# A change to a kernel

A Trainium2 kernel in Tile for eight cores. Each change is traced through the code before it is run; then its result is given, and at the end why.

## The inputs

From the reference program:

~~~python
D_MODEL = 2048
BATCH = 1
SEQ = 256
DEPTH = 1
CTX_LEN = 256
GRID_W = 64
RW_HEAD = 64
RW_WIDTH = D_MODEL // 2
RW_HEADS = RW_WIDTH // RW_HEAD
DECAY_LORA = 64
AAA_LORA = 64
CONV_W = 3
GN_EPS = 64e-5
MLA_HEADS = 8
QK_NOPE = 128
QK_ROPE = 64
QK_DIM = QK_NOPE + QK_ROPE
V_HEAD = 128
MLA_WIDTH = MLA_HEADS * V_HEAD
Q_LORA = 512
KV_LORA = 256
ROPE_BASE = 10000.0
Q_BLOCK = 128
EPS = 1e-6
IN_WIDTHS = (3 * RW_WIDTH,
             RW_WIDTH,
             2 * DECAY_LORA,
             2 * AAA_LORA,
             Q_LORA,
             KV_LORA,
             QK_ROPE,
             MLA_WIDTH,
             2 * D_MODEL)
IN_WIDTH = sum(IN_WIDTHS)
kernel_name = "hybrid_rwkv7_mla_prefix_dit_block"
f32 = jnp.float32
_drawn_inputs = setup_float32
def setup_float32(seed: int = 0) -> dict:
    key = jax.random.key(0)
    ks = iter(jax.random.split(key, 32))
    nrm = lambda shape, s: jax.random.normal(next(ks), shape, f32) * s
    D = D_MODEL
    conv_centre = jnp.array([0.0, 1.0, 0.0], f32)[None, :, None]
    return {
        "x": nrm((BATCH, SEQ, D), 1.0),
        "c": nrm((BATCH, D), 1.0),
        "ctx": nrm((BATCH, CTX_LEN, D), 1.0),
        "c_ctx": nrm((D,), 1.0),
        "norm_w": 1.0 + nrm((DEPTH, D), 0.05),
        "w_mod": nrm((DEPTH, D, 3 * D), 0.5 * D ** -0.5),
        "b_mod": nrm((DEPTH, 3 * D), 0.01),
        "w_in": nrm((DEPTH, D, IN_WIDTH), D ** -0.5),
        "conv_rkv": conv_centre + nrm((DEPTH, CONV_W, 3 * RW_WIDTH), 0.2),
        "w0": jax.random.uniform(next(ks), (DEPTH, 2, RW_WIDTH), f32, -4.0, 1.0),
        "w_decay_up": nrm((DEPTH, 2, DECAY_LORA, RW_WIDTH), 0.1 * DECAY_LORA ** -0.5),
        "a0": nrm((DEPTH, 2, RW_WIDTH), 0.5),
        "w_a_up": nrm((DEPTH, 2, AAA_LORA, RW_WIDTH), 0.5 * AAA_LORA ** -0.5),
        "k_k": 0.85 + nrm((DEPTH, RW_WIDTH), 0.05),
        "k_a": 1.0 + nrm((DEPTH, RW_WIDTH), 0.05),
        "r_k": nrm((DEPTH, RW_HEADS, RW_HEAD), 0.1),
        "ln_x_w": 1.0 + nrm((DEPTH, RW_WIDTH), 0.05),
        "ln_x_b": nrm((DEPTH, RW_WIDTH), 0.01),
        "q_norm_w": 1.0 + nrm((DEPTH, Q_LORA), 0.05),
        "w_uq": nrm((DEPTH, Q_LORA, MLA_HEADS * QK_DIM), Q_LORA ** -0.5),
        "kv_norm_w": 1.0 + nrm((DEPTH, KV_LORA), 0.05),
        "w_ukv": nrm((DEPTH, KV_LORA, MLA_HEADS * (QK_NOPE + V_HEAD)), KV_LORA ** -0.5),
        "q_gain": 1.0 + nrm((DEPTH, QK_DIM), 0.05),
        "k_gain": 1.0 + nrm((DEPTH, QK_DIM), 0.05),
        "w_branch_rwkv": nrm((DEPTH, RW_WIDTH, D), RW_WIDTH ** -0.5),
        "w_branch_mla": nrm((DEPTH, MLA_WIDTH, D), MLA_WIDTH ** -0.5),
        "w_out": nrm((DEPTH, D, D), D ** -0.5),
    }
def setup_float32(seed=0):
    import zlib
    import numpy as np
    out = dict(_drawn_inputs(seed))
    spreads = {}
    factors = {'c_ctx': 2.721,
     'norm_w': 3.056,
     'b_mod': 6.903,
     'w_decay_up': 64.0,
     'k_k': 200.0,
     'k_a': 5.99,
     'ln_x_w': 189.801,
     'ln_x_b': 200.0,
     'q_norm_w': 33.243,
     'w_uq': 6.361,
     'kv_norm_w': 34.882,
     'q_gain': 34.015,
     'k_gain': 34.458}
    for name, (base, spread) in spreads.items():
        noise = np.random.default_rng([zlib.crc32(name.encode()), seed]).standard_normal(out[name].shape)
        drawn = base * np.exp(spread * noise) if base else spread * noise
        out[name] = __import__('jax').numpy.asarray(drawn.astype(out[name].dtype))
    for name, factor in factors.items():
        out[name] = (out[name] * factor).astype(out[name].dtype)
    return out
def setup_inputs():
    return {k: jnp.asarray(v).astype(jnp.bfloat16) for k, v in setup_float32(0).items()}
~~~

## The kernel

This version passes the check below. Parts that the changes do not touch are left out, as marked.

~~~python
import numpy as np
import ml_dtypes
import concourse.bass as bass
import concourse.tile as tile
from concourse import mybir
ALL = ("core_a", "core_b", "hbm")
DUMP = None
def input_shard_spec():
    return {
        "w0": (None, None, ALL),
        "w_decay_up": (None, None, None, ALL),
        "a0": (None, None, ALL),
        "w_a_up": (None, None, None, ALL),
        "k_k": (None, ALL),
        "k_a": (None, ALL),
        "r_k": (None, ALL, None),
        "ln_x_w": (None, ALL),
        "ln_x_b": (None, ALL),
        "w_uq": (None, None, ALL),
        "w_ukv": (None, None, ALL),
        "w_branch_rwkv": (None, None, ALL),
        "w_branch_mla": (None, None, ALL),
        "w_out": (None, None, ALL),
    }
def _consts():
    i = np.arange(128)
    same = (i[:, None] // 32) == (i[None, :] // 32)
# ... lines 28 to 30 left out
    gt = same & (i[:, None] > i[None, :])
    ident = np.eye(128)
    head = (i[:, None] // 64) == (i[None, :] // 64)
    ipk = (i[:, None] % 32) == np.arange(32)[None, :]
    i64 = (i[:, None] % 64) == np.arange(64)[None, :]
    b2 = (i[:, None] // 64) == np.arange(2)[None, :]
    cols = [ident, le, lt, ge, gt, head, ipk, i64, b2, np.ones((128, 2)), ident - head / 64.0, b2 / 64.0]
    bf = np.concatenate([c.astype(np.float32) for c in cols], 1).astype(ml_dtypes.bfloat16)
    masks = np.zeros((128, 5, 2, 32), np.uint8)
    t = (i % 32)[:, None]
    s = np.arange(32)[None, :]
    for l in range(5):
# ... lines 43 to 45 left out
        masks[:, l, 1] = blk & ((t // b) % 2 == 0) & ((s // b) % 2 == 1)
    f32c = ident.astype(np.float32)
    tok = np.arange(256)
    inv = np.power(10000.0, -np.arange(0, 32, 2, dtype=np.float32) / 32)
# ... lines 50 to 55 left out
def kernel(tc, ins, outs):
    nc = tc.nc
    bf = mybir.dt.bfloat16
    f32 = mybir.dt.float32
    i32 = mybir.dt.int32
    AF = mybir.ActivationFunctionType
    OP = mybir.AluOpType
    V, A, G, T = nc.vector, nc.scalar, nc.gpsimd, nc.tensor
    SP = nc.sync
    GROUPS = [list(range(8))]
    pid = nc.partition_id()
    cb_np, cm_np, cf_np, rope_np = _consts()
    def dump(ap, name):
        if DUMP is not None:
            DUMP(tc, ap, name)
    def rsqrt(pool, out, v, n, name, iters=2, eng=None):
        y = pool.tile([128, n], f32, name=name + "_y")
        t = pool.tile([128, n], f32, name=name + "_t")
# ... lines 74 to 86 left out
    def broadcast(dst, src, stream):
        with tc.collective(replica_groups=GROUPS, shared_outs=[dst], sems=1, stream=stream) as cc:
            (recv,) = cc.sems
            inc = cc.remote_dma_broadcast_einops(dst, src, remote_sem=recv, repeat="R p f -> S p R f")
            cc.wait_inc(recv, inc, acquire=[dst])
    def after(inst, other, sync=True):
        tc.add_manual_dep(
            inst.ins, other.ins.name,
            mybir.DependencyInfo(
                mybir.DependencyClass.Sync if sync else mybir.DependencyClass.NoSync, mybir.DependencyReason.DATA
            ),
            reason="order",
        )
    cpool = tc.tile_pool(name="const", bufs=1)
    wpool = tc.tile_pool(name="wts", bufs=1)
    mpool = tc.tile_pool(name="main", bufs=1)
    pspool = tc.tile_pool(name="ps", bufs=1, space=bass.MemoryType.PSUM)
    ET = mybir.EngineType
    manual = tc.manual_schedule(engines={ET.PE, ET.DVE, ET.Activation})
    with cpool as cp, wpool as wp, mpool as mp, pspool as pp, manual:
        def ps(shape, dt=f32, tag="rw"):
            return pp.tile(shape, dt, tag=tag, bufs={"rw": 2, "rd": 2, "pj": 2, "ml": 2}[tag], name=tag)
# ... lines 109 to 111 left out
        rowsA = mp.tile([32, 128], bf, name="rowsA")
        A.dma_start(out=rowsA[0:16, :], in_=ins["c"][0].rearrange("(r f) -> r f", f=128))
        A.dma_start(out=rowsA[16:32, :], in_=ins["c_ctx"][:].rearrange("(r f) -> r f", f=128))
        cb = cp.tile([128, cb_np.shape[1]], bf, name="cb")
        cbt = nc.inline_tensor(cb_np, name="cbt")
        A.dma_start(out=cb[:], in_=cbt[:, :])
        cf = cp.tile([128, 128], f32, name="cf")
        A.dma_start(out=cf[:], in_=nc.inline_tensor(cf_np, name="cft")[:, :])
        identf = cf[:]
        ident, LE, LT, GE, GT, HB = [cb[:, i * 128:(i + 1) * 128] for i in range(6)]
        Ipk, I64, B2 = cb[:, 768:800], cb[:, 800:864], cb[:, 864:866]
        ONES = cb[:, 866:867]
        HC, B264 = cb[:, 868:996], cb[:, 996:998]
        early = tc.tile_pool(name="early", bufs=1)
        ep = early.__enter__()
        wm = ep.tile([128, 16, 2, 256], bf, name="wm")
        xs = ep.tile([128, 4, 2048], bf, name="xs")
        xsq = ep.tile([128, 2048], bf, name="xsq")
        xT = ep.tile([128, 16, 512], f32, name="xT")
        for b in range(4):
            src = ins["x"][0] if b < 2 else ins["ctx"][0]
            SP.dma_start(out=xs[:, b, :], in_=src[(b % 2) * 128:(b % 2) * 128 + 128, :])
        for k4 in range(4):
            for j in range(2):
                SP.dma_start(
                    out=wm[:, 4 * k4:4 * k4 + 4, j, :],
                    in_=w_mod[:, 4 * k4:4 * k4 + 4, bass.ds(pid * 256 + 2048 * j, 256)],
                )
        rowsN = mp.tile([29, 128], bf, name="rowsN")
        for j in range(2):
            G.dma_start(
                out=rowsN[25 + 2 * j:27 + 2 * j, :],
                in_=bm[bass.ds(pid * 256 + 2048 * j, 256)].rearrange("(r f) -> r f", f=128),
            )
        G.dma_start(out=rowsN[9:25, :], in_=ins["norm_w"][0].rearrange("(r f) -> r f", f=128))
        cvw = ins["conv_rkv"][0]
        for t in range(3):
            G.dma_start(out=rowsN[3 * t:3 * t + 3, :], in_=cvw[:, bass.ds(pid * 128 + 1024 * t, 128)])
        ones = cp.tile([128, 128], bf, name="ones")
        G.memset(ones[:], 1.0)
        w0row = mp.tile([128, 2, 128], bf, name="w0row")
        wdu = wp.tile([128, 2, 128], bf, name="wdu")
        wau = wp.tile([128, 2, 128], bf, name="wau")
        epsg = cp.tile([128, 1], f32, name="epsg")
        G.memset(epsg[:], 64e-5)
        G.memset(w0row[:], 0.0)
        G.memset(wdu[:], 0.0)
        G.memset(wau[:], 0.0)
        DTb = cp.tile([128, 2, 8, 128], bf, name="DTb")
        D = cp.tile([128, 2, 8, 32], bf, name="D")
        rowsB = mp.tile([13, 128], bf, name="rowsB")
        SP.dma_start(out=rowsB[0:1, :], in_=ins["k_k"][:, :])
        SP.dma_start(out=rowsB[1:2, :], in_=ins["k_a"][:, :])
        SP.dma_start(out=rowsB[2:3, :], in_=ins["r_k"][0].rearrange("h n -> (h n)").unsqueeze(0))
        SP.dma_start(out=rowsB[3:4, :], in_=ins["ln_x_w"][:, :])
        SP.dma_start(out=rowsB[4:5, :], in_=ins["ln_x_b"][:, :])
        SP.dma_start(out=rowsB[5:7, :], in_=ins["a0"][0])
        SP.dma_start(out=rowsB[7:11, :], in_=ins["q_norm_w"][0].rearrange("(r f) -> r f", f=128))
        SP.dma_start(out=rowsB[11:13, :], in_=ins["kv_norm_w"][0].rearrange("(r f) -> r f", f=128))
        SP.dma_start(out=w0row[0:1, :, :], in_=ins["w0"][:, :, :])
        G.memset(DTb[:], 0.0)
        for d in range(2):
            G.tensor_copy(D[:, d], Ipk.unsqueeze(1).to_broadcast([128, 8, 32]))
        strict = cp.tile([128, 2, 128], bf, name="strict")
        incl = cp.tile([128, 2, 128], bf, name="incl")
        G.tensor_copy(strict[:, 0, :], LT)
        G.tensor_copy(strict[:, 1, :], GT)
        G.tensor_copy(incl[:, 0, :], LE)
        G.tensor_copy(incl[:, 1, :], GE)
        def wload(name, n, off, step, gate=None, tag=None, parts=2, free=0):
            t = wp.tile([128, 16, n], bf, name=name, tag=tag or name)
            m = 16 // parts
            for hf in range(parts):
                i = SP.dma_start(
                    out=t[:, m * hf:m * hf + m, :],
                    in_=w_in[:, m * hf:m * hf + m, bass.ds(pid * step + off, n)] if step
                    else w_in[:, m * hf:m * hf + m, off:off + n],
                )
                if gate is not None and hf >= free:
                    after(i, gate)
            return t
        pr = ps([128, 32], bf, "ml")
        T.transpose(pr[:], rowsA[:], cb[0:32, 0:32])
        colA = mp.tile([128, 32], f32, name="colA")
        V.tensor_copy(colA[:], pr[:])
        thc = mp.tile([128, 32], f32, name="thc")
        A.activation(thc[:], colA[:], AF.Tanh, scale=0.5)
        V.tensor_scalar(thc[:], thc[:], 0.5, 0.5, OP.mult, OP.add)
        sc = mp.tile([128, 16, 2], bf, name="sc")
        V.tensor_tensor(
            sc[:].rearrange("p k c -> p c k"), thc[:].rearrange("p (c k) -> p c k", c=2),
            colA[:].rearrange("p (c k) -> p c k", c=2), OP.mult,
        )
        ss = mp.tile([128, 4], f32, name="ss")
        rs = mp.tile([128, 4], f32, name="rs")
        xsq2 = ep.tile([128, 2048], bf, name="xsq2")
        for b in (0, 2, 3):
            A.activation(xsq[:], xs[:, b, :], AF.Square, accum_out=ss[:, b:b + 1])
        V.tensor_tensor_reduce(xsq2[:], xs[:, 1, :], xs[:, 1, :], 1.0, 0.0, OP.mult, OP.add, accum_out=ss[:, 1:2])
        nlast = {}
        def newton(st):
            v = ss[:, 2 * st:2 * st + 2]
            V.tensor_scalar(v, v, 1.0 / 2048, 1e-6, OP.mult, OP.add)
            nlast[st] = rsqrt(mp, rs[:, 2 * st:2 * st + 2], v, 2, f"rx{st}", eng=G if st else V)
        def rsbc(st):
            prb = ps([128, 256], f32, "ml")
            for b2 in range(2):
                T.matmul(
                    prb[:, b2 * 128:b2 * 128 + 128], rs[:, 2 * st + b2:2 * st + b2 + 1].to_broadcast([128, 128]),
                    identf, start=True, stop=True,
                )
            rsb = ep.tile([128, 256], f32, name=f"rsb{st}")
            V.tensor_copy(rsb[:], prb[:])
            return rsb
        pts = {}
        def xtrans(b, gs=(0, 1)):
            for g in gs:
                pt = ps([128, 8, 128], bf, ("rw", "rd", "pj", "rw")[b])
                for k in range(8):
                    kt = 8 * g + k
                    T.transpose(pt[:, k, :], xs[:, b, kt * 128:kt * 128 + 128], ident)
                pts[b, g] = pt
        def xevac(b, g, rsb):
            dst = xT[:, 8 * g:8 * g + 8, b * 128:b * 128 + 128]
            b2 = b % 2
            rb = rsb[:, b2 * 128:b2 * 128 + 128].unsqueeze(1).to_broadcast([128, 8, 128])
            if b2 and g:
                xr = ep.tile([128, 8, 128], bf, tag="xr", bufs=1, name="xr")
                A.copy(xr[:], pts[b, g][:])
                after(G.tensor_tensor(dst, xr[:], rb, OP.mult), nlast[1], sync=False)
            else:
                V.tensor_tensor(dst, pts[b, g][:], rb, OP.mult)
        pmod = ps([128, 4, 2], f32, "ml")
        def modmm(k4):
            for kt in range(4 * k4, 4 * k4 + 4):
                for j in range(4):
                    T.matmul(
                        pmod[:, j, :], wm[:, kt, j // 2, (j % 2) * 128:(j % 2) * 128 + 128], sc[:, kt, :],
                        start=kt == 0 and j == 0, stop=kt == 15 and j == 3,
                    )
        xtrans(0)
        xtrans(1)
        newton(0)
        xtrans(2)
        rsb0 = rsbc(0)
        xevac(0, 0, rsb0)
        newton(1)
        xevac(0, 1, rsb0)
        xevac(1, 1, rsb0)
        xevac(1, 0, rsb0)
        modmm(0)
        xtrans(3, (0,))
        modmm(1)
        xtrans(3, (1,))
        rsb1 = rsbc(1)
        xevac(2, 0, rsb1)
        xevac(3, 1, rsb1)
        modmm(2)
        prn = ps([128, 29], bf, "ml")
        T.transpose(prn[:], rowsN[:], cb[0:29, 0:29])
        colN = mp.tile([128, 29], f32, name="colN")
        V.tensor_copy(colN[:], prn[:])
        dconv = wp.tile([128, 9, 128], bf, name="dconv")
        for j in range(9):
            A.activation(dconv[:, j, :], ident, AF.Copy, scale=colN[:, j:j + 1])
        modmm(3)
        modv = mp.tile([128, 8], f32, name="modv")
        lastm = V.tensor_tensor(
            modv[:].rearrange("p (j c) -> p j c", c=2), pmod[:],
            colN[:, 25:29].unsqueeze(2).to_broadcast([128, 4, 2]), OP.add,
        )
        modA = mp.tile([128, 8, 8], f32, name="modA")
        broadcast(modA[:], modv[:], "mod")
        pwarm = ps([128, 512], f32, "ml")
        for _ in range(8):
            T.matmul(pwarm[:], ident, xs[:, 0, 0:512], start=True, stop=True)
        w_lo = wload("w_lo", 128, 4096, 128, lastm, parts=4, free=2)
        w_k = wload("w_k", 128, 1024, 128, lastm)
        for d in range(2):
            after(SP.dma_start(out=wdu[64 * d:64 * d + 64, d, :], in_=ins["w_decay_up"][0, d]), lastm)
            after(SP.dma_start(out=wau[64 * d:64 * d + 64, d, :], in_=ins["w_a_up"][0, d]), lastm)
        hT = mp.tile([128, 16, 512], bf, name="hT", tag="hT")
        xevac(2, 1, rsb1)
        xevac(3, 0, rsb1)
        mav = modA[:].rearrange("p r (j c) -> p r j c", c=2)
        g1 = mp.tile([128, 2, 16], f32, name="g1")
        sh = mp.tile([128, 2, 16], f32, name="sh")
        for c in range(2):
            V.scalar_tensor_tensor(
                g1[:, c, :].rearrange("p (r b) -> p r b", b=2), mav[:, :, 2:4, c], 1.0,
                colN[:, 9:25].rearrange("p (r b) -> p r b", b=2), OP.add, OP.mult,
            )
            V.tensor_copy(sh[:, c, :].rearrange("p (r b) -> p r b", b=2), mav[:, :, 0:2, c])
        def modulate(c, kts=range(16)):
            for kt in kts:
                h = hT[:, kt, 256 * c:256 * c + 256]
                hi = xT[:, kt, 256 * c:256 * c + 256]
                e = ("VAGVVAGVAVGVAVAV", "VAGVVAGVAVGAVGAV")[c][kt]
                if e == "A":
                    A.activation(h, hi, AF.Identity, bias=sh[:, c, kt:kt + 1], scale=g1[:, c, kt:kt + 1])
                else:
                    (G if e == "G" else V).tensor_scalar(
                        h, hi, g1[:, c, kt:kt + 1], sh[:, c, kt:kt + 1], OP.mult, OP.add
                    )
        modulate(0)
        pr2 = ps([128, 13], bf, "ml")
        T.transpose(pr2[:], rowsB[:], cb[0:13, 0:13])
        colB = mp.tile([128, 13], f32, name="colB")
        V.tensor_copy(colB[:], pr2[:])
        kk_c, ka_c, rk_c, lnw_c, lnb_c = [colB[:, i:i + 1] for i in range(5)]
        modulate(1)
        early.__exit__(None, None, None)
        late = tc.tile_pool(name="late", bufs=1, reuse_waits="tile")
        lp = late.__enter__()
        def proj(dst, w, c, kts=range(16)):
            cs = slice(256 * c, 256 * c + 256)
            for kt in kts:
                T.matmul(dst[:, cs], w[:, kt, :], hT[:, kt, cs], start=kt == 0, stop=kt == 15)
        lo = mp.tile([128, 512], bf, name="lo")
        loA = mp.tile([128, 8, 512], bf, name="loA", tag="loA")
        pl = ps([128, 512], f32, "rw")
        puk = ps([128, 512], f32, "rd")
        puv = ps([128, 512], f32, "pj")
        proj(pl, w_lo, 0)
        V.tensor_copy(lo[:, 0:256], pl[:, 0:256])
        broadcast(loA[:, :, 0:256], lo[:, 0:256], "lorx")
        proj(pl, w_lo, 1)
        lastlo = A.copy(lo[:, 256:512], pl[:, 256:512])
        broadcast(loA[:, :, 256:512], lo[:, 256:512], "lorc")
        w_v = wload("w_v", 128, 2048, 128, lastlo)
        wuq = wp.tile([128, 4, 192], bf, name="wuq")
        wukv = wp.tile([128, 2, 256], bf, name="wukv")
        after(SP.dma_start(out=wuq[:], in_=ins["w_uq"][0].rearrange("(kt p) n -> p kt n", p=128)), lastlo)
        after(SP.dma_start(out=wukv[:], in_=ins["w_ukv"][0].rearrange("(kt p) n -> p kt n", p=128)), lastlo)
        cm = cp.tile([128, 5, 2, 32], mybir.dt.uint8, name="cm")
        after(SP.dma_start(
            out=cm[:].rearrange("p a b c -> p (a b c)"), in_=nc.inline_tensor(cm_np, name="cmt")[:, :]
        ), lastlo)
        w_r = wload("w_r", 128, 0, 128, lastlo)
        w_kr = wload("w_kr", 64, 5120, 0, lastlo)
        gains = mp.tile([128, 2, 192], bf, name="gains")
        after(SP.dma_start(out=gains[:, 0, :], in_=ins["q_gain"][0].partition_broadcast(128)), lastlo)
        after(SP.dma_start(out=gains[:, 1, :], in_=ins["k_gain"][0].partition_broadcast(128)), lastlo)
        rope = cp.tile([128, 2, 2, 64], f32, name="rope")
        after(SP.dma_start(
            out=rope[:].rearrange("p a b c -> p (a b c)"), in_=nc.inline_tensor(rope_np, name="ropet")[:, :]
        ), lastlo)
        w_zr = wload("w_zr", 128, 3072, 128, lastlo)
        gb = mp.tile([128, 256], bf, name="gb")
        after(SP.dma_start(out=gb[:], in_=bm[bass.ds(pid * 256 + 4096, 256)].partition_broadcast(128)), lastlo)
        w_zm = wload("w_zm", 128, 5184, 128, lastlo, tag="w_v")
        w_gm = wload("w_gm", 256, 8256, 256, lastlo)
        w_gr = wload("w_gr", 256, 6208, 256, lastlo)
        wbm = wp.tile([128, 8, 256], bf, name="wbm", tag="w_lo")
        after(SP.dma_start(out=wbm[:], in_=ins["w_branch_mla"][0].rearrange("(kt p) n -> p kt n", p=128)), lastlo)
        wbr = wp.tile([128, 8, 256], bf, name="wbr", tag="w_k")
        after(SP.dma_start(out=wbr[:], in_=ins["w_branch_rwkv"][0].rearrange("(kt p) n -> p kt n", p=128)), lastlo)
        wo = wp.tile([128, 16, 256], bf, name="wo")
        after(SP.dma_start(out=wo[:], in_=ins["w_out"][0].rearrange("(kt p) n -> p kt n", p=128)), lastlo)
        wg = wp.tile([128, 16, 256], bf, name="wg")
        after(SP.dma_start(out=wg[:], in_=w_mod[:, :, bass.ds(pid * 256 + 4096, 256)]), lastlo)
        xres = mp.tile([128, 2, 256], bf, name="xres")
        after(SP.dma_start(
            out=xres[:], in_=ins["x"][0].rearrange("(b p) n -> p b n", p=128)[:, :, bass.ds(pid * 256, 256)]
        ), lastlo)
        a0h = mp.tile([128, 2], f32, name="a0h")
        G.tensor_scalar(a0h[:], colB[:, 5:7], 0.5, None, OP.mult)
        kah = mp.tile([128, 2], f32, name="kah")
        G.tensor_scalar(kah[:, 0:1], ka_c, 0.5, None, OP.mult)
        G.tensor_scalar(kah[:, 1:2], ka_c, -0.5, 1.0, OP.mult, OP.add)
        wuq2 = wp.tile([128, 2, 4, 192], bf, name="wuq2")
        wukv2 = wp.tile([128, 2, 2, 256], bf, name="wukv2")
        wsplit = [(wuq, wuq2, 4, 7), (wukv, wukv2, 2, 11)]
        for w, w2, n, c0 in wsplit:
            for k in range(n):
                G.tensor_scalar(w2[:, 0, k, :], w[:, k, :], colB[:, c0 + k:c0 + k + 1], None, OP.mult)
        def f_wl():
            for w, w2, n, c0 in wsplit:
                for k in range(n):
                    V.scalar_tensor_tensor(
                        w2[:, 1, k, :], w[:, k, :], colB[:, c0 + k:c0 + k + 1], w2[:, 0, k, :],
                        OP.mult, OP.subtract,
                    )
        f_wl()
        ubs = {}
        def evac_u(pu, S, name):
            ub = mp.tile([128, S, 260], bf, name=name + "_u")
            G.memset(ub[:, :, 0:2], 0.0)
            G.memset(ub[:, :, 258:260], 0.0)
            A.copy(ub[:, :, 2:258], pu.rearrange("p (s t) -> p s t", s=S))
            ubs[name] = ub
        def conv(t, S, name, tag):
            pc = ps([128, S, 256], f32, tag)
            for j in range(3):
                T.matmul(pc[:], dconv[:, 3 * t + j, :], ubs[name][:, :, 1 + j:257 + j], start=j == 0, stop=j == 2)
            return pc[:].rearrange("p s t -> p (s t)")
        proj(puk, w_k, 0)
        proj(puk, w_k, 1)
        evac_u(puk[:], 2, "k")
        kT = lp.tile([128, 512], bf, name="kT", tag="kT")
        kx = lp.tile([128, 512], bf, name="kx", tag="kx")
        ksq = lp.tile([128, 512], bf, name="ksq", tag="ksq")
        kkn = lp.tile([128, 512], bf, name="kkn")
        twd = lp.tile([128, 512], bf, name="twd", tag="twd")
        lw = lp.tile([128, 4, 2, 128], bf, name="lw", tag="lw")
        kss = mp.tile([128, 8], f32, name="kss")
        krs = mp.tile([128, 8], f32, name="krs")
        krb = mp.tile([128, 8, 64], bf, name="krb")
        lsq = lp.tile([128, 6, 512], bf, name="lsq", tag="lsq")
# ... lines 421 to 423 left out
        for d in range(2):
            pa = ps([128, 512], f32, "rd")
            T.matmul(pa[:], wau[:, d, :], loA[:, 1, :], start=True, stop=True)
            tha = lp.tile([128, 512], bf, tag="tha", bufs=2, name="tha")
            thas.append((pa, tha))
        pkf = conv(1, 2, "k", "rw")
        A.activation(ksq[:], pkf, AF.Square, scale=kk_c)
        V.tensor_scalar(kx[:], pkf, kk_c, None, OP.mult)
        V.tensor_copy(kT[:], pkf)
        pws = []
        for hb in range(2):
            pw = ps([128, 2, 256], f32, "ml" if hb else "rw")
            for b2 in range(2):
                b = 2 * hb + b2
                T.matmul(
                    pw[:, b2, :], twd[:, b * 128:b * 128 + 128], wdu[:].rearrange("p a c -> p (a c)"),
                    start=True, stop=False,
                )
                T.matmul(pw[:, b2, :], ones[:], w0row[:].rearrange("p a c -> p (a c)"), start=False, stop=True)
            thw = lp.tile([128, 512], f32, tag="thw", bufs=2, name="thw")
            A.activation(thw[:], pw[:].rearrange("p a c -> p (a c)"), AF.Tanh, scale=0.5)
            pws.append(thw)
        pss = ps([128, 8], f32, "ml")
        for b in range(4):
            T.matmul(pss[:, 2 * b:2 * b + 2], ksq[:, b * 128:b * 128 + 128], B2, start=True, stop=True)
        for d in range(2):
            A.activation(thas[d][1][:], thas[d][0][:], AF.Tanh, scale=0.5, bias=a0h[:, d:d + 1])
        thas = [t[1] for t in thas]
        V.tensor_scalar(kss[:], pss[:], 1e-12, None, OP.add)
# ... lines 453 to 458 left out
        proj(puv, w_v, 0, range(0, 8))
        pkb = ps([128, 512], f32, "ml")
        for b in range(4):
            T.matmul(
                pkb[:, b * 128:b * 128 + 128], krb[:, 2 * b:2 * b + 2, :].rearrange("p a c -> p (a c)"), ident,
                start=True, stop=True,
            )
        kap = lp.tile([128, 2, 512], bf, name="kap", tag="kap")
        bet = lp.tile([128, 2, 512], bf, name="bet", tag="bet")
        KK = lp.tile([128, 2, 512], bf, name="KK", tag="KK")
        bh = lp.tile([128, 2, 512], bf, name="bh")
        Kh = lp.tile([128, 2, 512], bf, name="Kh")
        rho = lp.tile([128, 2, 256], bf, name="rho")
        kms = lp.tile([128, 2, 256], bf, name="kms")
        PC = lp.tile([128, 4, 4, 2], bf, name="PC")
        vT = lp.tile([128, 512], bf, name="vT")
        rT = lp.tile([128, 256], bf, name="rT")
        keep = []
        for d in range(2):
            mats = (LT, LE, GT) if d == 0 else (GT, GE, LT)
            E1 = lp.tile([128, 512], bf, tag="E1", bufs=2, name="E1")
            E2 = lp.tile([128, 256], bf, tag="E2", bufs=2, name="E2")
            E3 = lp.tile([128, 512], bf, tag="E3", bufs=2, name="E3")
            E4 = lp.tile([128, 512], bf, tag="E4", bufs=2, name="E4")
            bn = lp.tile([128, 512], bf, tag="bn", bufs=2, name="bn")
            km = lp.tile([128, 512], bf, tag="km", bufs=2, name="km")
            na = lp.tile([128, 512], bf, tag="na", bufs=2, name="na")
            fm = lp.tile([128, 512], bf, tag="fm", bufs=2, name="fm")
            pcs = []
            for i, m in enumerate(mats):
                pc = ps([128, 512], f32, ("rw", "rd", "ml")[i])
                for b in range(4):
                    T.matmul(pc[:, b * 128:b * 128 + 128], lw[:, b, d, :], m, start=True, stop=True)
                pcs.append(pc)
            A.activation(E1[:], pcs[0][:], AF.Exp)
            A.activation(E3[:], pcs[1][:], AF.Exp, scale=-1.0)
            V.tensor_scalar(na[:], thas[d][:], -0.5, -0.5, OP.mult, OP.add)
            if d == 0:
# ... lines 497 to 508 left out
        def mk_km(d):
            pcs, E2, E4, bn, km, fm, E3 = keep[d]
            V.tensor_scalar(fm[:], thas[d][:], kah[:, 0:1], kah[:, 1:2], OP.mult, OP.add)
            V.tensor_tensor(km[:], fm[:], kT[:], OP.mult)
            V.tensor_tensor(KK[:, d, :], km[:], E3[:], OP.mult)
        proj(puv, w_v, 0, range(8, 16))
        proj(puv, w_v, 1, range(0, 4))
        Rt = lp.tile([128, 2, 8, 128], bf, name="Rt", tag="Rt")
        bht = lp.tile([128, 8, 128], bf, name="bht", tag="thw", bufs=2)
        Kht = lp.tile([128, 8, 128], bf, name="Kht", tag="kap2")
        Vt = lp.tile([128, 4, 128], bf, name="Vt")
        NT = lp.tile([128, 2, 8, 128], bf, name="NT", tag="NT")
        AkT = lp.tile([128, 2, 8, 128], bf, name="AkT", tag="AkT")
        Bb = lp.tile([128, 2, 4, 128], bf, name="Bb", tag="lw")
        Bk = lp.tile([128, 2, 4, 128], bf, name="Bk", tag="thw", bufs=2)
        X = lp.tile([128, 2, 8, 32], bf, name="X")
        DT = lp.tile([128, 2, 8, 32], bf, name="DT")
        TR = lp.tile([128, 2, 8, 128], bf, name="TR")
        def tposes(src, tag="rw"):
            pt = ps([128, 8, 128], bf, tag)
            for b in range(4):
                for d in range(2):
                    T.transpose(pt[:, 2 * b + d, :], src[:, d, b * 128:b * 128 + 128], ident)
            return pt
        def amat(dst, lhs, rhs, h, half, mask, tag, pool=False):
            pm = ps([128, 2, 2, 128], f32, tag)
            for b2 in range(2):
                b = 2 * half + b2
                for d in range(2):
                    T.matmul(
                        pm[:, b2, d, :], lhs[64 * h:64 * h + 64, d, b * 128:b * 128 + 128],
                        rhs[64 * h:64 * h + 64, d, b * 128:b * 128 + 128], start=True, stop=True,
                    )
            dv = dst[:, h, 4 * half:4 * half + 4, :].rearrange("p (b d) c -> p b d c", d=2)
# ... lines 543 to 549 left out
        def mlev(l):
            return cm[:, l].unsqueeze(1).to_broadcast([128, 4, 2, 32])
        def dview(h):
            return D[:, h].rearrange("p (b d) c -> p b d c", d=2)
        pxs = {}
        def st_px1(h, l):
            px = ps([128, 8, 32], f32, "rd")
            for s in range(8):
                T.matmul(px[:, s, :], NT[:, h, s, :], Ipk if l == 0 else D[:, h, s, :], start=True, stop=True)
            pxs[h] = px
        def st_dt(h):
            V.transpose(DT[:, h].rearrange("p s c -> p (s c)"), D[:, h].rearrange("p s c -> p (s c)"))
            for q in range(4):
                V.tensor_copy(
                    DTb[32 * q:32 * q + 32, h, :, 32 * q:32 * q + 32], DT[32 * q:32 * q + 32, h]
                )
        def st_pred(h, l):
            V.copy_predicated(dview(h), mlev(l), pxs[h][:].rearrange("p (b d) c -> p b d c", d=2))
        def st_px2(h):
            px = ps([128, 8, 32], f32, "rd")
            for s in range(8):
                T.matmul(px[:, s, :], DTb[:, h, s, :], X[:, h, s, :], start=True, stop=True)
            pxs[h] = px
        fills = []
        def f_e4():
            for d in range(2):
                A.activation(keep[d][2][:], keep[d][0][2][:], AF.Exp)
        pur = ps([128, 512], f32, "pj")
        def f_r(part):
            return lambda: proj(pur, w_r, 0, range(4 * part, 4 * part + 4))
        def f_rc():
            evac_u(pur[:, 0:256], 1, "r")
        def f_rd():
            A.copy(rT[:], conv(0, 1, "r", "pj"))
        def fill(n=1):
            for _ in range(n):
                if fills:
                    fills.pop(0)()
        def f_rt():
            ptk = tposes(kap)
            A.copy(Rt[:, :, :, 0:64], ptk[:].rearrange("p s (h c) -> p h s c", h=2))
        def f_vt():
            ptv = ps([128, 4, 128], bf, "rw")
            for b in range(4):
                T.transpose(ptv[:, b, :], vT[:, b * 128:b * 128 + 128], ident)
            A.copy(Vt[:], ptv[:])
        def f_ak(h, half):
            return lambda: amat(AkT, KK, kap, h, half, strict, "rw", True)
        def f_pak(h):
            def run():
                pak = ps([128, 8, 64], f32, "rw")
                for s in range(8):
                    T.matmul(
                        pak[:, s, :], AkT[:, h, s, :], Vt[:, s // 2, 64 * h:64 * h + 64], start=True, stop=True
                    )
                A.copy(Rt[:, h, :, 64:128], pak[:])
            return run
        pqs = ps([128, 6], f32, "ml")
        lsum = mp.tile([128, 6], f32, name="lsum")
        qraw = lp.tile([128, 2, 192], f32, name="qraw", tag="qraw")
        kvraw = lp.tile([128, 4, 256], f32, name="kvraw", tag="kvraw")
        krr = lp.tile([128, 4, 64], f32, name="krr")
        scr = lp.tile([128, 192], bf, name="scr")
        sq = mp.tile([128, 10], f32, name="sq")
        st = {}
        def f_pqs():
            for b in range(2):
                for k in range(4):
                    T.matmul(
                        pqs[:, b:b + 1], lsq[:, k, b * 128:b * 128 + 128], ONES, start=k == 0, stop=k == 3
                    )
            for b in range(4):
                for k in range(2):
                    T.matmul(
                        pqs[:, 2 + b:3 + b], lsq[:, 4 + k, b * 128:b * 128 + 128], ONES, start=k == 0, stop=k == 1
                    )
            V.tensor_copy(lsum[:], pqs[:])
        def f_q(b):
            def run():
                if b == 0:
                    st["q"] = ps([128, 2, 192], f32, "ml")
                for i in range(8):
                    T.matmul(
                        st["q"][:, b, :], loA[:, 2 + i // 2, b * 128:b * 128 + 128], wuq2[:, i % 2, i // 2, :],
                        start=i == 0, stop=i == 7,
                    )
                if b == 1:
                    A.copy(qraw[:], st["q"][:])
            return run
        def f_kv(b):
            def run():
                if b % 2 == 0:
                    st["kv"] = ps([128, 2, 256], f32, "ml")
                for i in range(4):
                    T.matmul(
                        st["kv"][:, b % 2, :], loA[:, 6 + i // 2, b * 128:b * 128 + 128],
                        wukv2[:, i % 2, i // 2, :], start=i == 0, stop=i == 3,
                    )
                if b % 2:
                    A.copy(kvraw[:, b - 1:b + 1, :], st["kv"][:])
            return run
        def f_kr(b):
            def run():
                if b == 0:
                    st["kr"] = ps([128, 4, 64], f32, "pj")
                for kt in range(16):
                    T.matmul(
                        st["kr"][:, b, :], hT[:, kt, b * 128:b * 128 + 128], w_kr[:, kt, :],
                        start=kt == 0, stop=kt == 15,
                    )
                if b == 3:
                    A.copy(krr[:], st["kr"][:])
            return run
# ... lines 663 to 673 left out
        def f_seq(*fs):
            def run():
                for f in fs:
                    f()
            return run
        def f_vu():
            evac_u(puv[:], 2, "v")
        def f_vconv():
            st["pv"] = conv(2, 2, "v", "pj")
        def f_vT():
            A.copy(vT[:], st["pv"])
        def f_rconv():
            st["pr"] = conv(0, 1, "r", "pj")
        def f_rT():
            A.copy(rT[:], st["pr"])
        fills += [f_seq(f_vu, f_ak(0, 0)), f_ak(0, 1), f_ak(1, 0), f_ak(1, 1), f_e4, f_vconv, f_seq(f_vT, f_rt), f_r(0),
                  f_r(1), f_vt, f_r(2), f_r(3), f_seq(f_rc, f_pak(0)), f_pak(1), f_rconv, f_seq(f_rT, f_pqs)]
        def st_x(h):
            A.copy(X[:, h], pxs[h][:])
# ... lines 693 to 718 left out
        rkt = lp.tile([128, 256], bf, name="rkt")
        prod = lp.tile([128, 256], bf, name="prod")
# ... lines 721 to 724 left out
        st_dt(1)
        ptb = tposes(bh, "rd")
        A.copy(bht[:], ptb[:])
        ptK = tposes(Kh, "rd")
        V.tensor_copy(Kht[:], ptK[:])
        for h in range(2):
            for half in range(2):
                ptr = ps([128, 4, 128], f32, "rw")
                for s4 in range(4):
                    s = 4 * half + s4
                    T.matmul(ptr[:, s4, :], DTb[:, h, s, :], Rt[:, h, s, :], start=True, stop=True)
                (V.tensor_copy if half == 0 else A.copy)(TR[:, h, 4 * half:4 * half + 4, :], ptr[:])
        Pd = []
        for q in range(4):
            Pd.append(lp.tile([128, 8, 64], bf, tag="tha" if q < 2 else "na", bufs=2, name="Pd"))
# ... lines 740 to 743 left out
        Mt = lp.tile([128, 4, 8, 64], bf, name="Mt", tag="NT")
        Bh = lp.tile([128, 4, 8, 64], bf, name="Bh", tag="AkT")
        pms = [ps([128, 8, 64], f32, ("rd", "rw")[q // 2]) for q in range(4)]
        for q in range(4):
            r = slice(32 * q, 32 * q + 32)
            for h in range(2):
                hh = slice(64 * h, 64 * h + 64)
                for s in range(8):
                    T.matmul(
                        pms[q][hh, s, :], TR[r, h, s, 0:64], bht[r, s, hh], start=True, stop=True,
                        tile_position=(32 * q, 64 * h),
                    )
            V.tensor_tensor(Mt[:, q], pms[q][:], Pd[q][:], OP.add)
        pbs = [ps([128, 8, 64], f32, ("rd", "rw")[q // 2]) for q in range(4)]
        for q in range(4):
            r = slice(32 * q, 32 * q + 32)
            for h in range(2):
                hh = slice(64 * h, 64 * h + 64)
                for s in range(8):
                    T.matmul(
                        pbs[q][hh, s, :], Kht[r, s, hh], Vt[r, s // 2, hh], start=True, stop=False,
                        tile_position=(32 * q, 64 * h),
                    )
                    T.matmul(
                        pbs[q][hh, s, :], bht[r, s, hh], TR[r, h, s, 64:128], start=False, stop=True,
                        tile_position=(32 * q, 64 * h),
                    )
            A.copy(Bh[:, q], pbs[q][:])
        QT = lp.tile([128, 4, 128], bf, name="QT", tag="twd")
        def f_b(dst, lhs, h):
            return lambda: amat(dst, lhs, rho, h, 0, incl, "pj")
        def f_qt():
            pq = ps([128, 4, 128], f32, "pj")
            for s in range(4):
                for h in range(2):
                    hh = slice(64 * h, 64 * h + 64)
                    T.matmul(pq[hh, s, :], TR[:, h, s, 0:64], Bb[:, h, s, :], start=True, stop=True)
            V.tensor_tensor(
                QT[:].rearrange("p (b d) t -> p b d t", d=2), pq[:].rearrange("p (b d) t -> p b d t", d=2),
                rho[:].rearrange("p d (b t) -> p b d t", t=128), OP.add,
            )
        py = []
        def f_intra(h):
            def run():
                py.append(ps([128, 256], f32, "rw"))
                hh = slice(64 * h, 64 * h + 64)
                for b in range(2):
                    for d in range(2):
                        s = 2 * b + d
                        o = py[h][hh, b * 128:b * 128 + 128]
                        T.matmul(o, Vt[:, b, hh], Bk[:, h, s, :], start=d == 0 and b == 0, stop=False)
                        T.matmul(o, TR[:, h, s, 64:128], Bb[:, h, s, :], start=False, stop=False)
            return run
        zs = {}
        def f_z(w, name, part):
            def run():
                if part == 0:
                    zs[name] = ps([128, 512], f32, "pj")
                proj(zs[name], w, 0, range(4 * part, 4 * part + 4))
                if part == 3:
                    pz = zs[name][:, 0:256]
                    th = lp.tile([128, 256], bf, name=name + "_th")
                    A.activation(th[:], pz, AF.Tanh, scale=0.5)
                    V.tensor_scalar(th[:], th[:], 0.5, 0.5, OP.mult, OP.add)
                    z = lp.tile([128, 256], bf, name=name + "_z")
                    V.tensor_tensor(z[:], th[:], pz, OP.mult)
                    zs[name] = z
            return run
        Hc = lp.tile([128, 256], f32, name="Hc", tag="fm", bufs=2)
        Gc = lp.tile([128, 256], f32, name="Gc", tag="fm", bufs=2)
        def f_hc():
            pcf = ps([128, 256], f32, "pj")
            T.matmul(pcf[:], HB, prod[:], start=True, stop=True)
            V.tensor_tensor(Hc[:], pcf[:], vT[:, 0:256], OP.mult)
            V.scalar_tensor_tensor(Hc[:], Hc[:], lnb_c, zs["zr"][:], OP.add, OP.mult)
            V.tensor_scalar(Gc[:], zs["zr"][:], lnw_c, None, OP.mult)
        vq = mp.tile([128, 6], f32, name="vq")
        rq = mp.tile([128, 6], f32, name="rq")
        vk = mp.tile([128, 4], f32, name="vk")
        rk2 = mp.tile([128, 8], f32, name="rk2")
        qn = lp.tile([128, 2, 192], f32, name="qn")
        kn = lp.tile([128, 4, 192], f32, name="kn")
        vt2 = lp.tile([128, 4, 128], bf, name="vt2")
        tmp = lp.tile([128, 2, 2, 64], f32, name="ropetmp", tag="E4", bufs=2)
        tm2 = lp.tile([128, 2, 2, 64], f32, name="ropetm2", tag="E4", bufs=2)
        qx = lp.tile([128, 2, 3, 128], bf, name="qx", tag="qraw")
        kx4 = lp.tile([128, 4, 4, 128], bf, name="kx4", tag="kvraw")
        qT4 = lp.tile([128, 2, 3, 128], bf, name="qT4")
        kT4 = lp.tile([128, 4, 4, 128], bf, name="kT4", tag="lsq")
        PT = lp.tile([128, 4, 256], bf, name="PT")
        def f_sq():
            for b in range(2):
                A.activation(scr[:], qraw[:, b, :], AF.Square, accum_out=sq[:, b:b + 1])
            for b in range(4):
                A.activation(scr[:, 0:128], kvraw[:, b, 0:128], AF.Square, accum_out=sq[:, 2 + b:3 + b])
                A.activation(scr[:, 0:64], krr[:, b, :], AF.Square, accum_out=sq[:, 6 + b:7 + b])
        def f_rq():
            V.tensor_scalar(vq[:, 0:2], lsum[:, 0:2], 1e-6 / 512, 1e-12, OP.mult, OP.add)
            V.scalar_tensor_tensor(vq[:, 0:2], sq[:, 0:2], 1.0 / 192, vq[:, 0:2], OP.mult, OP.add)
            V.tensor_scalar(vq[:, 2:6], lsum[:, 2:6], 1.0 / 256, 1e-6, OP.mult, OP.add)
            rsqrt(mp, rq[:], vq[:], 6, "rq", eng=G)
            G.tensor_tensor(vk[:], rq[:, 2:6], rq[:, 2:6], OP.mult)
            G.tensor_tensor(vk[:], vk[:], sq[:, 2:6], OP.mult)
            G.tensor_tensor(vk[:], vk[:], sq[:, 6:10], OP.add)
            G.tensor_scalar(vk[:], vk[:], 1.0 / 192, 1e-6, OP.mult, OP.add)
        def f_rk():
            rsqrt(mp, rk2[:, 0:4], vk[:], 4, "rk2", eng=G)
            G.tensor_tensor(rk2[:, 4:8], rk2[:, 0:4], rq[:, 2:6], OP.mult)
        def f_qn():
            for b in range(2):
                V.scalar_tensor_tensor(
                    qn[:, b, :], qraw[:, b, :], rq[:, b:b + 1], gains[:, 0, :], OP.mult, OP.mult
                )
            for b in range(4):
                A.activation(vt2[:, b, :], kvraw[:, b, 128:256], AF.Copy, scale=rq[:, 2 + b:3 + b])
        def f_kn():
            for b in range(4):
                V.scalar_tensor_tensor(
                    kn[:, b, 0:128], kvraw[:, b, 0:128], rk2[:, 4 + b:5 + b], gains[:, 1, 0:128], OP.mult, OP.mult
                )
                V.scalar_tensor_tensor(
                    kn[:, b, 128:192], krr[:, b, :], rk2[:, b:b + 1], gains[:, 1, 128:192], OP.mult, OP.mult
                )
        def f_rope(i):
            src = (qn, kn)[i]
            def run():
                rot = src[:, 0:2, 128:192]
                rv = rot.rearrange("p b (a w f) -> p b a w f", a=2, w=2)
                tv = tmp[:, i].rearrange("p b (a w f) -> p b a w f", a=2, w=2)
                sv = rope[:, :, 1, :].rearrange("p b (a w f) -> p b a w f", a=2, w=2)
                for w in range(2):
                    G.tensor_tensor(tv[:, :, :, w, :], rv[:, :, :, 1 - w, :], sv[:, :, :, w, :], OP.mult)
                G.tensor_tensor(tm2[:, i], rot, rope[:, :, 0, :], OP.mult)
                G.tensor_tensor(rot, tm2[:, i], tmp[:, i], OP.add)
            return run
        def f_split(i):
            x4, src, n = ((qx, qn, 2), (kx4, kn, 4))[i]
            def run():
                if n == 4:
                    G.memset(kx4[:, :, 3, 64:128], 0.0)
                A.copy(x4[:, :, 0, :], src[:, :, 0:128])
                G.tensor_tensor(x4[:, :, 1, :], src[:, :, 0:128], x4[:, :, 0, :], OP.subtract)
                A.copy(x4[:, :, 2, 0:64], src[:, :, 128:192])
                lo_dst = x4[:, :, 2, 64:128] if n == 2 else x4[:, :, 3, 0:64]
                V.tensor_tensor(lo_dst, src[:, :, 128:192], x4[:, :, 2, 0:64], OP.subtract)
                if n == 4:
                    V.tensor_copy(kx4[:, :, 2, 64:128], kx4[:, :, 2, 0:64])
            return run
        def f_tq():
            ptq = ps([128, 6, 128], bf, "ml")
            for i in range(6):
                T.transpose(ptq[:, i, :], qx[:, i // 3, i % 3, :], ident)
            V.tensor_copy(qT4[:].rearrange("p a b c -> p (a b) c"), ptq[:])
        def f_tk(hb):
            def run():
                ptk4 = ps([128, 2, 4, 128], bf, "ml")
                for b2 in range(2):
                    for i in range(4):
                        T.transpose(ptk4[:, b2, i, :], kx4[:, 2 * hb + b2, i, :], ident)
                (A.copy if hb else V.tensor_copy)(
                    kT4[:].rearrange("p i b t -> p b i t")[:, 2 * hb:2 * hb + 2], ptk4[:]
                )
            return run
        scale = 192.0 ** -0.5
        att = {}
        def f_sc(b, part):
            prs = ((0, 0), (0, 1), (1, 0), (2, 2), (2, 3))
            def run():
                if part == 0:
                    att[b] = ps([128, 512], f32, "ml")
                for j in ((0, 1), (2, 3), (4,))[part]:
                    qi, ki = prs[j]
# ... lines 916 to 919 left out
                if part == 2:
                    mx = mp.tile([128, 1], f32, tag="mx", bufs=2, name="mx")
                    V.reduce_max(mx[:], att[b][:], axis=mybir.AxisListType.X)
                    V.tensor_scalar(mx[:], mx[:], -scale, None, OP.mult)
                    att["mx", b] = mx
            return run
        def f_sm(b):
            def run():
                P = lp.tile([128, 512], bf, tag="E3", bufs=2, name="P")
                sm = mp.tile([128, 1], f32, tag="sm", bufs=2, name="sm")
                A.activation(P[:], att[b][:], AF.Exp, bias=att["mx", b][:], scale=scale, accum_out=sm[:])
                V.reciprocal(sm[:], sm[:])
                V.tensor_scalar(P[:], P[:], sm[:], None, OP.mult)
                att["P", b] = P
            return run
        def f_pt(b):
            def run():
                ptp = ps([128, 4, 128], bf, "ml")
                for j in range(4):
                    T.transpose(ptp[:, j, :], att["P", b][:, j * 128:j * 128 + 128], ident)
                V.tensor_copy(PT[:, :, b * 128:b * 128 + 128], ptp[:])
            return run
        o_m = lp.tile([128, 256], bf, name="o_m")
        omA = mp.tile([128, 8, 256], bf, name="omA", tag="omA")
        def f_om():
            pom = ps([128, 256], f32, "ml")
            for j in range(4):
                T.matmul(pom[:], vt2[:, j, :], PT[:, j, :], start=j == 0, stop=j == 3)
            V.tensor_tensor(o_m[:], pom[:], zs["zm"][:], OP.mult)
            broadcast(omA[:], o_m[:], "oml")
        gates = lp.tile([128, 4, 256], bf, name="gates", tag="KK")
        pgs = {}
        def f_g(j, part):
            w = w_gr if j < 2 else w_gm
            def run():
                if part == 0:
                    pgs[j] = ps([128, 256], f32, "pj")
                for kt in range(4 * part, 4 * part + 4):
                    T.matmul(
                        pgs[j][:], w[:, kt, (j % 2) * 128:(j % 2) * 128 + 128], hT[:, kt, 0:256],
                        start=kt == 0, stop=kt == 15,
                    )
                if part == 3:
                    A.activation(gates[:, j, :], pgs[j][:], AF.Tanh, scale=0.5)
                    V.tensor_scalar(gates[:, j, :], gates[:, j, :], 0.5, 0.5, OP.mult, OP.add)
            return run
        gx = mp.tile([128, 256], f32, name="gx")
        def f_gx():
            pgm = ps([128, 256], f32, "pj")
            for kt in range(16):
                T.matmul(
                    pgm[:], sc[:, kt, 0:1].to_broadcast([128, 128]), wg[:, kt, :], start=kt == 0, stop=kt == 15
                )
            V.tensor_tensor(gx[:], pgm[:], gb[:], OP.add)
# ... lines 974 to 978 left out
        Z = lp.tile([128, 16, 2, 64], bf, name="Z", tag="Rt")
# ... lines 980 to 983 left out
        scq = mp.tile([128, 1], f32, name="scq")
        def zin(h, d, k):
            if k == 1:
                b, q = orders[d][0]
                return Bh[64 * h:64 * h + 64, q, 2 * b + d, :]
            return Z[64 * h:64 * h + 64, k, d, :]
        def inter(k, h):
            for d in range(2):
                b, q = orders[d][k]
                T.matmul(
                    py[h][64 * h:64 * h + 64, b * 128 + 32 * q:b * 128 + 32 * q + 32], zin(h, d, k),
                    QT[64 * h:64 * h + 64, 2 * b + d, 32 * q:32 * q + 32], start=False, stop=k == 15 and d == 1,
                )
        for k in range(1, 15):
            for h in range(2):
                hh = slice(64 * h, 64 * h + 64)
                pz = ps([128, 2, 64], f32, "rd")
                for d in range(2):
                    b, q = orders[d][k]
# ... lines 1003 to 1013 left out
        yb = lp.tile([128, 256], bf, name="yb")
# ... lines 1015 to 1017 left out
        pyc = ps([128, 256], f32, "rw")
        T.matmul(pyc[:], HC, yb[:], start=True, stop=True)
        ysq = lp.tile([128, 256], bf, name="ysq")
        A.activation(ysq[:], pyc[:], AF.Square)
        yc = lp.tile([128, 256], f32, name="yc", tag="E1", bufs=2)
        V.tensor_tensor(yc[:], pyc[:], Gc[:], OP.mult)
        pvr = ps([128, 4], f32, "rd")
        for b in range(2):
            T.matmul(pvr[:, 2 * b:2 * b + 2], ysq[:, b * 128:b * 128 + 128], B264, start=True, stop=True)
        sd = mp.tile([128, 4], f32, name="sd")
        A.activation(sd[:], pvr[:], AF.Sqrt, bias=epsg[:])
        V.reciprocal(sd[:], sd[:])
        rnb = mp.tile([128, 4, 64], bf, name="rnb")
        V.tensor_copy(rnb[:], sd[:].unsqueeze(2).to_broadcast([128, 4, 64]))
        pnb = ps([128, 256], f32, "rd")
        for b in range(2):
            T.matmul(
                pnb[:, b * 128:b * 128 + 128], rnb[:, 2 * b:2 * b + 2, :].rearrange("p a c -> p (a c)"), ident,
                start=True, stop=True,
            )
        V.tensor_tensor(yc[:], yc[:], pnb[:], OP.mult)
        o_r = lp.tile([128, 256], bf, name="o_r")
        V.tensor_tensor(o_r[:], yc[:], Hc[:], OP.add)
        dump(o_r[:], "o_r")
        orA = mp.tile([128, 8, 256], bf, name="orA", tag="orA")
# ... lines 1043 to 1049 left out
        mm = lp.tile([128, 2, 256], f32, name="mm", tag="bet")
# ... lines 1051 to 1056 left out
        for b in range(2):
            ts = slice(128 * b, 128 * b + 128)
            mg = lp.tile([128, 2, 128], bf, name="mg", tag="kT" if b else "ksq")
            for j in range(2):
# ... lines 1061 to 1063 left out
                t = lp.tile([128, 128], f32, tag="bn", bufs=2, name="mr")
                V.tensor_tensor(t[:], pb[:], gates[:, j, ts], OP.mult)
                V.tensor_tensor(mg[:, j, :], t[:], mm[:, j, ts], OP.add)
            mgA = mp.tile([128, 8, 256], bf, name=f"mgA{b}", tag="hT" if b else "omA")
# ... lines 1068 to 1070 left out
        for b in range(2):
# ... lines 1072 to 1079 left out
            t = lp.tile([128, 256], f32, tag="fm", bufs=2, name="mf")
            fin = lp.tile([128, 256], bf, name="fin", tag="kx" if b else "twd")
            V.tensor_tensor(t[:], pf[:], gx[:], OP.mult)
            V.tensor_tensor(fin[:], t[:], xres[:, b, :], OP.add)
            finA = mp.tile([128, 8, 256], bf, name=f"finA{b}", tag="loA" if b else "orA")
# ... lines 1085 to 1090 left out
~~~

## The check

Each version is built for the chip and then run in the instruction-level simulator with its race detector on. The run must end, and the outputs must be finite and agree with the reference within bounds. A version can fail by a data race, a semaphore race, a deadlock, NaN or inf, wrong values, a read of memory that it has not written, or a refusal by the build. The simulator fills memory that was never written with NaN and refuses most reads of bytes that still belong to an earlier tile. Tile gives a tile its slot at its first write; tiles of one tag take their slots in the order in which the code first writes them, while other ready work may be reordered; a deadlock over slots is found when the kernel is built.

## Change 1, to the kernel above

~~~diff
--- before.py
+++ after.py
@@ -253,27 +253,30 @@
         xtrans(1)
         newton(0)
         xtrans(2)
+        def warm(n):
+            pwarm = ps([128, 512], f32, "ml")
+            for _ in range(n):
+                T.matmul(pwarm[:], ident, xs[:, 0, 0:512], start=True, stop=True)
+        warm(3)
         rsb0 = rsbc(0)
         xevac(0, 0, rsb0)
         newton(1)
         xevac(0, 1, rsb0)
         xevac(1, 1, rsb0)
         xevac(1, 0, rsb0)
+        warm(4)
         modmm(0)
         xtrans(3, (0,))
         modmm(1)
+        warm(2)
         xtrans(3, (1,))
-        rsb1 = rsbc(1)
-        xevac(2, 0, rsb1)
-        xevac(3, 1, rsb1)
-        modmm(2)
-        prn = ps([128, 29], bf, "ml")
+        prn = ps([128, 29], bf, "rd")
         T.transpose(prn[:], rowsN[:], cb[0:29, 0:29])
         colN = mp.tile([128, 29], f32, name="colN")
         V.tensor_copy(colN[:], prn[:])
+        rsb1 = rsbc(1)
+        modmm(2)
         dconv = wp.tile([128, 9, 128], bf, name="dconv")
-        for j in range(9):
-            A.activation(dconv[:, j, :], ident, AF.Copy, scale=colN[:, j:j + 1])
         modmm(3)
         modv = mp.tile([128, 8], f32, name="modv")
         lastm = V.tensor_tensor(
@@ -282,9 +285,11 @@
         )
         modA = mp.tile([128, 8, 8], f32, name="modA")
         broadcast(modA[:], modv[:], "mod")
-        pwarm = ps([128, 512], f32, "ml")
-        for _ in range(8):
-            T.matmul(pwarm[:], ident, xs[:, 0, 0:512], start=True, stop=True)
+        xevac(2, 0, rsb1)
+        xevac(3, 1, rsb1)
+        for j in range(9):
+            A.activation(dconv[:, j, :], ident, AF.Copy, scale=colN[:, j:j + 1])
+        warm(8)
         w_lo = wload("w_lo", 128, 4096, 128, lastm, parts=4, free=2)
         w_k = wload("w_k", 128, 1024, 128, lastm)
         for d in range(2):
~~~

### Trace

1. Hunks, in order.
 - Hunk 1a: `warm(n)` is defined. Each call takes a new [128, 512] f32 tile of tag "ml" (one 2 KiB bank, two slots) and writes it n times from `ident` and `xs[:, 0, 0:512]`. `warm(3)` precedes `rsbc(0)`.
 - Hunk 1b: `warm(4)` goes before `modmm(0)` and `warm(2)` between `modmm(1)` and `xtrans(3, (1,))`.
 - Hunk 1c: `prn` moves from tag "ml" to "rd"; its transpose and the `colN` copy go before `rsbc(1)`.
 - Hunk 1d: `xevac(2, 0)`, `xevac(3, 1)` and the nine `dconv` activations move below the "mod" broadcast.
 - Hunk 2: the inline eight-matmul `pwarm` becomes `warm(8)`, after those moved lines.
 No SBUF tile is added, so no SBUF sum changes.

2. Operands of the new matmuls. `ident` is bf16 [128, 128] and `xs[:, 0, 0:512]` is bf16 [128, 512]. The output is 512 fp32 columns, exactly one bank, which is the Trainium skill's limit for one matmul under PSUM. `xs` block 0 is loaded by `SP.dma_start(out=xs[:, b, :], ...)` in the b = 0 trip, and `xtrans(0)` has already read it. `cb` arrives by DMA, and `T.transpose(pr[:], ...)` has already read it. The operands are legal and written.

3. The "ml" slots, by hand, in first-write order.
 - `pr` takes slot 0; its one reader is the `colA` copy on V.
 - `warm(3)` takes slot 1, with three matmuls and no reader.
 - `prb` of `rsbc(0)` takes a slot that is free by then: slot 0 after `colA`, or slot 1 after the third warm matmul. Take slot 0.
 - `warm(4)` takes slot 1.
 - `pmod` is named earlier by `pmod = ps([128, 4, 2], f32, "ml")`, but it is first written in `modmm(0)`. It takes slot 0 after `V.tensor_copy(rsb[:], prb[:])`, or slot 1 after the warm burst.
 - `warm(2)` takes the slot that `pmod` does not hold.
 - `prb` of `rsbc(1)` takes that same slot after the two warm matmuls.
 - `warm(8)` takes either slot, after `modv` has read `pmod` or after `rsb1` is copied.
 - `pr2` then takes the other slot.
 At most two are live at once, and `pmod` keeps its slot from `modmm(0)` to `modv`.

4. Does `pmod` being held while "ml" tiles are requested close a cycle? Between `modmm(0)` and `modv` the requests are `warm(2)` and `prb` of `rsbc(1)`. The former frees its slot by PE work alone. The latter needs only that slot and `rs[:, 2:4]`, and V's `rsb1` copy comes in V's order before `modv`. The call order of `pmod` before `warm(3)` does not reserve a slot, since the slot comes at the first write. No cycle through "ml".

5. Can a warm burst spoil `pmod`'s partial sum? `modmm` sets start only at kt = 0, j = 0; its other groups depend on the cleared bits of the bank. `warm(2)` issues `start=True` twice while `pmod` is open after kt = 7. The Trainium skill, on PSUM, confines a start's clearing to the 2 KiB bank that holds the output, and live tiles do not share a bank. By step 3 `warm(2)` is in the other bank. Then kt = 8 to 15 accumulates on intact bits. `rsbc(1)` writes with start at columns 0 and 128 of its own bank, each a single closed group. The sum survives.

6. `prn` in "rd". The two "rd" slots hold `pts[1, 0]` and `pts[1, 1]` from `xtrans(1)`. Their readers are `xevac(1, 1, rsb0)` (A copy into `xr`, then G) and `xevac(1, 0, rsb0)` (V multiply). Both are written above the `prn` transpose in the code, so a slot frees without any later PE instruction. The V multiply needs `rsb0`, which needs `rsbc(0)`, earlier on PE. The A copy needs only `pts[1, 1]` and `xr`. Next in "rd" come `puk` and later tiles; `prn` frees after `colN`. The [128, 29] bf16 tile is under one bank and matches the dtype of `rowsN`.

7. Fixed order on the three manual engines.
 - PE: `xtrans(0..2)`, warm 3, `rsbc(0)`, warm 4, `modmm(0)`, `xtrans(3, 0)`, `modmm(1)`, warm 2, `xtrans(3, 1)`, `prn`, `rsbc(1)`, `modmm(2)`, `modmm(3)`, warm 8.
 - V: `newton(0)`, `rsb0`, `xevac(0, 0)`, the scaling in `newton(1)`, `xevac(0, 1)`, `xevac(1, 0)`, `colN`, `rsb1`, `modv`, `xevac(2, 0)`.
 - A: three Squares, the copy for (1, 1), the copy for (3, 1), nine `dconv`.
 Question: does an earlier V or A entry need a PE entry that in turn waits for a later one? `xtrans(3, (0,))` and `(1,)` need "rw" slots freed by `xevac(0, 0)` and `xevac(0, 1)`, both before `colN`. `colN` needs `prn`, whose slot needs step 6's entries. `rsb1` needs `rsbc(1)`, whose input comes from G's Newton work after V's scaling. `modv` needs `modmm(3)` and `colN`. All these point backwards, so nothing loops.

8. The delayed evacuations. `pts[2, 0]` stays in "pj" until after `modv`; `pts[3, 1]` stays in "rw" until its A copy. Who asks for "pj" or "rw" meanwhile? No line between `xtrans(3, (1,))` and `xevac(3, 0, rsb1)`. The next are `pl` ("rw") and `puv` ("pj"), below both modulate calls. `xevac(2, 1)` and `xevac(3, 0)` also stay ahead of them. Closed by `pl = ps([128, 512], f32, "rw")` standing after all four.

9. `xr` has one buffer. The second `A.copy(xr...)` for (3, 1) waits for the G multiply of (1, 1), which needs `rsb0` and the NoSync edge to `nlast[1]`. `newton(1)` sets that key before `xevac(1, 1)`. G's Newton needs `ss` columns 2 and 3, from the Squares at the head of A's order and V's scaling in `newton(1)`. The body of `rsqrt` is partly left out, but its call is unmoved. No wait runs from G's earlier work to the later A copy.

10. Moved reads. `dconv` reads `colN`, written before it and still under that name. `modv` reads `colN[:, 25:29]`, also after. `rsb1` is produced before its four readers. The first reader of `dconv` is `conv(1, 2, "k", "rw")`, far below. `modulate` reads `xT` for c = 0 (tokens 0 to 255, blocks 0 and 1) and c = 1 (blocks 2 and 3), after all eight xevacs. Every byte has its writer first.

11. The broadcast now precedes A and V work that it once followed. Its input is `modv` alone and its destination `modA`; none of the moved lines produces either. Even if the receive were waited for on one of these engines, every core has sent after its own `modv`, which needs nothing below the broadcast. The gates on `lastm` are unchanged and still name the `modv` instruction.

12. Early-pool lifetime. `warm(8)` is still the last reader of `xs` and stands above `early.__exit__`; the moved users of `xT`, `xr` and `rsb1` do as well. The late pool's waits go by tile, so the accessors are tracked as before. The removed inline block carried no increment and no reader of `pwarm`; the printed lines use that name nowhere else.

13. Weighing. No fault is found. The arithmetic of every moved line is unchanged, and the warm results are never read. The riskiest new access is the `start=True` of `warm(2)` beside the open `pmod` group; it closes because `pmod` holds its own "ml" slot until `modv`. The second is `prn` in "rd", closed by the two `xevac(1, …)` lines above it. The forecast is that the version passes.

Verdict before the run: it passes the check (chance of passing: 91 in 100).

### Result

The version passed the check.

## Why change 1 passed

A near version deadlocked:

~~~text
concourse.bass_interp.DeadlockException: Deadlock detected!
Tile mgA0_2194 (needed by I-2196, InstRemoteDMABroadcastHostgenTriggerAnt from kernel.py::88) is waiting for a slot of tag 'omA' of pool 'main' (bufs=1); all of that tag's slots are held by omA_1482.
Tile finA0_2270 (needed by I-2272, InstRemoteDMABroadcastHostgenTriggerAnt from kernel.py::88) is waiting for a slot of tag 'orA' of pool 'main' (bufs=1); all of that tag's slots are held by orA_1939.
Tile ml_347 (needed by I-348, InstMatmult from kernel.py::219) is waiting for a slot of tag 'ml' (without tag= or offset=, a tile's tag is its name) of pool 'ps' (bufs=2); all of that tag's slots are held by ml_195, ml_260.
[cut]
~~~

From that version to this one:

~~~diff
--- before.py
+++ after.py
@@ -254,6 +254,6 @@
         newton(0)
         xtrans(2)
-        pwarm = ps([128, 512], f32, "ml")
         def warm(n):
+            pwarm = ps([128, 512], f32, "ml")
             for _ in range(n):
                 T.matmul(pwarm[:], ident, xs[:, 0, 0:512], start=True, stop=True)
~~~

The place that could break is the two-slot "ml" tag while `pmod` is open. `pmod` holds one slot from `modmm(0)` until `modv` reads it, so `rsbc(1)` must obtain the other one. It can, because `pwarm = ps([128, 512], f32, "ml")` stands inside `warm`: each burst is its own tile, released after its own matmuls. After `warm(2)` the second slot comes free by PE work alone.

In the near version that line stood once, above `def warm(n)`. One tile then lived from `warm(3)` to its last writer, `warm(8)`. With `pmod` it filled the tag: "all of that tag's slots are held by ml_195, ml_260", likely `pmod` and `pwarm`. `ml_347`, needed by a Matmult, is likely `prb` of `rsbc(1)`. `modmm(3)`, which `modv` needs, and `warm(8)` both come behind `rsbc(1)` in PE's manual order, so neither holder could be released. The waits of mgA0_2194 and finA0_2270 are likely consequences.

The kernel before the change was safe because its only `pwarm` was first written after `modmm(3)`, below `rsbc(1)`.

The rule, slots taken at first write and held until the last accessor, comes from the stated Tile behaviour; the message shows the full tag.

The trace in hindsight. Steps 3 and 4 decided it: a new "ml" tile per call, and a `warm(2)` slot that frees "by PE work alone" before `rsbc(1)`. The recount agrees: `modmm(0)` and `modmm(1)` cover kt 0 to 7, leaving 8 to 15. Step 13 ranked the `start=True` of `warm(2)` first, while the near run shows the slot cycle to be the closest break; step 4 had closed that cycle. Step 9 leaned on `rsqrt`, partly left out, and said so. The result settles the slot doubts of steps 4, 6 and 8 for the build. That an open `pmod` sum survives `warm(2)` on a chip is not run; step 5 rests it on the skill's zero-region rule.

To carry over. When a helper that writes a PSUM tile is called several times around an open accumulation on a tag with few slots, check whether the tile is made per call or once: a tile made once keeps its slot until the last call, and any tile needed in between must still find a slot.
